# A change to a kernel

A Trainium2 kernel in Tile. Each change is traced through the code before it is run; then its result is given, and at the end why.

## The inputs

From the reference program:

~~~python
D_MODEL = 1024
BATCH = 1
SEQ = 1024
DEPTH = 1
GRID_W = 64
CTX_LEN = 256
D_MIX = D_MODEL
N_GROUPS = 4
D_GROUP = D_MIX // N_GROUPS
CONV_WIDTH = 31
FNET_HEADS = 4
FNET_HEAD_DIM = D_GROUP // FNET_HEADS
NA_HEADS = 4
NA_HEAD_DIM = D_GROUP // NA_HEADS
NA_WIN_ROWS = 8
NA_WIN_COLS = 16
NA_QBLOCK_COLS = 16
NA_KBLOCK_COLS = NA_QBLOCK_COLS + NA_WIN_COLS
SSM_GROUP_CH = 16
SSM_GROUPS = D_GROUP // SSM_GROUP_CH
SSM_STATE = 64
D_FF = 4 * D_MODEL
EPS = 1e-6
COLS_CONV = 2 * D_GROUP
COLS_FNET = D_GROUP
COLS_NA = 3 * D_GROUP
COLS_SSM = D_GROUP
IN_COLS = COLS_CONV + COLS_FNET + COLS_NA + COLS_SSM
kernel_name = "hybrid_parallel_group_dit_block"
_first_inputs = setup_inputs
_narrow_inputs = setup_inputs
~~~

The reference program's inputs, by name, type and shape:

~~~text
x: float32 [1, 1024, 1024]
c: float32 [1, 1024]
ctx: float32 [1, 256, 1024]
c_ctx: float32 [1024]
w_mod: float32 [1, 1024, 6144]
b_mod: float32 [1, 6144]
g_norm_mix: float32 [1, 1024]
w_in: float32 [1, 1024, 1792]
conv_w_dw: float32 [1, 31, 256]
conv_b_dw: float32 [1, 256]
conv_ln_g: float32 [1, 256]
conv_ln_b: float32 [1, 256]
conv_w_pw: float32 [1, 256, 256]
conv_b_pw: float32 [1, 256]
fnet_w: float32 [1, 256, 256]
fnet_b: float32 [1, 256]
na_rpb: float32 [1, 4, 15, 31]
ssm_a_re: float32 [1, 2, 16, 64]
ssm_a_im: float32 [1, 2, 16, 64]
ssm_log_dt: float32 [1, 2, 16]
ssm_b_re: float32 [1, 2, 16, 64, 16]
ssm_b_im: float32 [1, 2, 16, 64, 16]
ssm_c_re: float32 [1, 2, 16, 16, 64]
ssm_c_im: float32 [1, 2, 16, 16, 64]
ssm_d: float32 [1, 256]
ssm_w_glu: float32 [1, 256, 512]
ssm_b_glu: float32 [1, 512]
g_group: float32 [1, 1024]
w_out: float32 [1, 1024, 1024]
b_out: float32 [1, 1024]
g_norm_mlp: float32 [1, 1024]
w_ff1: float32 [1, 1024, 4096]
b_ff1: float32 [1, 4096]
w_ff2: float32 [1, 4096, 1024]
b_ff2: float32 [1, 1024]
g_final: float32 [1024]
~~~

## The kernel

This version passes the check below. Parts that the changes do not touch are left out, as marked.

~~~python
from contextlib import ExitStack
import numpy as np
import concourse.bass as bass
import concourse.tile as tile
from concourse import mybir
F32 = mybir.dt.float32
F32R = mybir.dt.float32r
I32 = mybir.dt.int32
AF = mybir.ActivationFunctionType
ALU = mybir.AluOpType
AX = mybir.AxisListType
PSUM = bass.MemoryType.PSUM
DRAM = bass.MemoryType.DRAM
P = 128
T = 1024
H = 512
TC = 256
EPS = 1e-6
MAGIC = 12582912.0
TWO_PI = 6.2831845
PI_ = 3.14159225
NQ = 190
COLS = {}
# ... lines 24 to 30 left out
NCOLS = _n
CST = {}
# ... lines 33 to 37 left out
NCST = _n
def ap(t, off, pat):
    return bass.AP(tensor=t.tensor, offset=t.offset + off, ap=[list(p) for p in pat])
def body(tc, A, out, dbg=None):
    nc = tc.nc
    V, S, G, PE, SP = nc.vector, nc.scalar, nc.gpsimd, nc.tensor, nc.sync
    dbg = dbg or {}
    NG, NS, NM, NF, NA = False, False, True, False, True
    es = ExitStack()
    def open_pool(name, side=None, space=None, stack=None):
        kw = dict(name=name, bufs=1)
        if space is not None:
            kw["space"] = space
        if side is not None:
            kw["side"] = side
        if space is not DRAM:
            kw["reuse_waits"] = "tile"
        return (stack or es).enter_context(tc.tile_pool(**kw))
    def tap(name, src):
        if name in dbg:
            SP.dma_start(dbg[name], src)
# ... lines 59 to 61 left out
    wts = open_pool("wts", "left", stack=low)
    gv = open_pool("gv", "left", stack=low)
# ... lines 64 to 66 left out
    cur = {}
    def psum_phase(**tags):
        if cur:
            cur["stack"].close()
        cur["stack"] = ExitStack()
        cur["pool"] = open_pool("psum", space=PSUM, stack=cur["stack"])
        cur["tags"] = tags
    def ps_tile(tag, name, n=512):
        return cur["pool"].tile([P, n], F32, name=name, tag=tag, bufs=cur["tags"][tag])
    def mm_tile(name="mm"):
        return ps_tile("mm", name)
    def at_tile(name="at"):
        return ps_tile("at", name)
    psum_phase(mm=2, at=4, gv=1, gn=1)
    cols = const.tile([P, NCOLS], F32, name="cols")
    SP.dma_start(cols, A["cols"])
    ident = const.tile([P, P], F32, name="ident")
    SP.dma_start(ident, A["cst"][:, 0:P])
    cst = clow.tile([P, NCST - P], F32, name="cst")
    SP.dma_start(cst, A["cst"][:, P:])
    def C(name, i=0, n=1):
        o, w = COLS[name]
        return cols[:, o + i:o + i + n]
    def K(name):
        o, w = CST[name]
        return cst[:, o - P:o - P + w]
    inv256 = clow.tile([P, P], F32, name="inv256")
    V.memset(inv256, 1.0 / 256)
    invc = const.tile([P, 2], F32, name="invc")
    V.memset(invc[:, 0:1], 1.0 / 1024)
    V.memset(invc[:, 1:2], 1.0 / 256)
    epsc = const.tile([P, 1], F32, name="epsc")
    V.memset(epsc, EPS)
    mod = const.tile([P, 6, 8, 2], F32, name="mod")
    gsc = const.tile([P, 8, 2], F32, name="gsc")
    gsc2 = const.tile([P, 8], F32, name="gsc2")
    gb2 = const.tile([P, 8], F32, name="gb2")
    sT = clow.tile([P, 8, 32], F32, name="sT")
    V.memset(sT, 0.0)
    cc = C("cc", 0, 16)
    cth = const.tile([P, 16], F32, name="cth")
    S.activation(cth, cc, AF.Tanh, scale=0.5)
    V.scalar_tensor_tensor(sT[:, :, 0:2], cth.rearrange("p (k v) -> p k v", v=2), 1.0,
                           cc.rearrange("p (k v) -> p k v", v=2), ALU.add, ALU.mult)
    def gemv(pool, wm, n, place, pt=None):
        pg = (pt or at_tile)("pg")
        for k in range(8):
            q = k % 4
            PE.matmul(pg[32 * q:32 * q + 32, :n], sT[:, k, :], wm(k), start=k < 4, stop=k >= 4,
                      skip_group_check=True)
        rows = pool.tile([P, n], F32, name="gv_rows", tag="gv_rows", bufs=2)
        S.copy(rows, pg[:, :n])
        pc = (pt or at_tile)("pc")
        for b in range(n // P):
            PE.matmul(pc[:, 2 * b:2 * b + 2], rows[:, b * P:(b + 1) * P], K("sel"), start=True, stop=True)
        for b in range(n // P):
            place(b, pc[:, 2 * b:2 * b + 2])
    def set_mod(t, k, src):
        V.tensor_scalar(mod[:, t, k, :src.shape[-1]], src, 0.5, C("b_mod", t * 8 + k), ALU.mult, ALU.add)
    def rsqrt(pool, src, n, scale=1.0):
        rt = lambda name, dt=F32: pool.tile([P, 4], dt, name=name, tag=name, bufs=2)[:, :n]
# ... lines 128 to 139 left out
    def rstd_col(pool, pt, acc, n, wi, newton=True):
        nb = n // P
        pa = pt("pa")
        for b in range(nb):
            PE.matmul(pa[:, b:b + 1], acc[:, b * P:(b + 1) * P], invc[:, wi:wi + 1], start=True, stop=True)
        if not newton:
            sd = pool.tile([P, 4], F32, name="sd", tag="sd", bufs=2)
            S.activation(sd[:, :nb], pa[:, :nb], AF.Sqrt, bias=epsc)
            rc = pool.tile([P, 4], F32, name="rc", tag="rc", bufs=2)
            V.reciprocal(rc[:, :nb], sd[:, :nb])
            return rc
        return rsqrt(pool, pa[:, :nb], nb)
    def rstd_row(pt, rc, n):
        pb = pt("pb")
        for b in range(n // P):
            PE.matmul(pb[:, b * P:(b + 1) * P], rc[:, b:b + 1].to_broadcast([P, P]), ident, start=True, stop=True)
        return pb
    def rstd_bc(pool, acc, n, wi, pt, newton=True):
        return rstd_row(pt, rstd_col(pool, pt, acc, n, wi, newton), n)
    def sumsq(pool, xs, n, eng=V):
        acc = pool.tile([P, n], F32, name="acc", tag="sqa", bufs=2)
        for k in range(8):
            if k == 0:
                S.activation(acc, xs[k], AF.Square)
            else:
                sq = pool.tile([P, n], F32, name="sq", tag="nt", bufs=3)
                S.activation(sq, xs[k], AF.Square)
                eng.tensor_tensor(acc, acc, sq, ALU.add)
        return acc
    def normchunk(pool, x, n, g, sh, pb, name, tag, hpool):
        t = pool.tile([P, n], F32, name="nt", tag="nt", bufs=3)
        V.scalar_tensor_tensor(t, x, g, pb[:, :n], ALU.mult, ALU.mult)
        nb = 32 if tag == "h" else 16
        hi = hpool.tile([P, n], F32R, name=name + "h", tag=tag, bufs=nb)
        S.activation(hi, t, AF.Identity, bias=sh)
        lo = hpool.tile([P, n], F32R, name=name + "l", tag=tag, bufs=nb)
        V.scalar_tensor_tensor(lo, t, sh, hi.bitcast(F32), ALU.add, ALU.subtract)
        return hi, lo
    def modnorm(pool, acc, xs, n, gcol, scol, name, tag, hpool, order=range(8)):
        pb = rstd_bc(pool, acc, n, 0, at_tile, NM)
        hl_ = {k: normchunk(pool, xs[k], n, gcol(k), scol(k), pb, name, tag, hpool) for k in order}
        return [hl_[k][0] for k in range(8)], [hl_[k][1] for k in range(8)]
    def load_w(src, lo_eng=None, name="w"):
        raw = wts.tile([P, 8, P], F32, name="wraw", tag="wraw", bufs=3)
        SP.dma_start(raw, src)
        hi = wts.tile([P, 8, P], F32R, name="whi", tag="whi", bufs=3)
        S.activation(hi, raw, AF.Copy)
        lo = wts.tile([P, 8, P], F32R, name="wlo", tag="wlo", bufs=3)
        (lo_eng or G).tensor_tensor(lo, raw, hi.bitcast(F32), ALU.subtract)
        return hi, lo
    def mm3(o, pairs):
        n = len(pairs)
        for i, (sh, sl, mh, ml) in enumerate(pairs):
            PE.matmul(o, sh, mh, start=i == 0, stop=False)
            PE.matmul(o, sh, ml, start=False, stop=False)
            PE.matmul(o, sl, mh, start=False, stop=i == n - 1)
    def split(dst_hi, dst_lo, src, lo_eng=None):
        S.activation(dst_hi, src, AF.Copy)
        (lo_eng or G).tensor_tensor(dst_lo, src, dst_hi.bitcast(F32), ALU.subtract)
    def group_norm_d(pool, g, src, dst):
        sq = [pool.tile([P, H], F32, name="gsq", tag="gsq", bufs=2) for _ in range(2)]
        for m in range(2):
            S.activation(sq[m], src[m], AF.Square)
        V.tensor_tensor(sq[0], sq[0], sq[1], ALU.add)
        rs = rstd_bc(pool, sq[0], H, 1, lambda name: ps_tile("gn", name), NG)
        for m in range(2):
            V.scalar_tensor_tensor(src[m], src[m], C("g_group", 2 * g + m), rs, ALU.mult, ALU.mult)
            SP.dma_start(dst[m], src[m])
    qk_d = dram.tile([512, T], F32, name="qk_d")
    kc_d = dram.tile([256, TC], F32, name="kc_d")
    v_d = dram.tile([T, 256], F32, name="v_d")
    vc_d = dram.tile([TC, 256], F32, name="vc_d")
    u_d = dram.tile([2, P, T], F32, name="u_d")
    us_d = dram.tile([256, 8, 160], F32, name="us_d")
    kb = dram.tile([16, 16, 15, 16], F32, name="kb")
    ys_d = dram.tile([256, 8, P], F32, name="ys_d")
    yg_d = dram.tile([2, 2, P, T], F32, name="yg_d")
    st = ExitStack()
    p1 = open_pool("p1", "left", stack=st)
    xt = []
    def load_x(hf):
        x = [p1.tile([P, 2, H], F32, name="x", tag="x", bufs=8) for _ in range(4)]
        for q in range(4):
            SP.dma_start(x[q], A["xT"][:, 2 * q:2 * q + 2, hf * H:(hf + 1) * H])
        xt.append([x[k // 2][:, k % 2, :] for k in range(8)])
    hh, hl = [[], []], [[], []]
    def norm_x(hf, pb, k):
        a_, b_ = normchunk(p1, xt[hf][k], H, gsc[:, k, 0:1], mod[:, 0, k, 0:1], pb, "x", "h", hp)
        hh[hf].append(a_)
        hl[hf].append(b_)
    pbs = []
    for hf in range(2):
        load_x(hf)
        pbs.append(rstd_bc(p1, sumsq(p1, xt[hf], H, (V, G)[hf]), H, 0, at_tile, NS))
    FIRST = (12, 13, 8)
    cw = {}
    def load_wm(k):
        r = [p1.tile([P, 4, 256], F32, name="wm", tag="wm", bufs=3),
             wts.tile([P, 4, 256], F32, name="wm", tag="wraw", bufs=3)]
        for q in range(2):
            SP.dma_start(r[q], A["wmodA"][k][:, 4 * q:4 * q + 4, :])
        return lambda k_: r[k_ // 4][:, k_ % 4, :]
    for k in range(8):
        gemv(p1, load_wm(k), 256, lambda b, src, k=k: set_mod(b, k, src))
        V.tensor_scalar(gsc[:, k, :], mod[:, 1, k, :], 1.0, C("g_mix", k), ALU.add, ALU.mult)
        if k < 3:
            cw[FIRST[k]] = load_w(A["w_in"][FIRST[k]], V)
        for hf in range(2):
            norm_x(hf, pbs[hf], k)
    st.close()
    cts = ExitStack()
    xp = open_pool("ctxp", "left", stack=cts)
    mod_state = [0, None]
    MODS = 16
    gvp = ps_tile("gv", "gvp")
    def mods(n):
        for _ in range(n):
            i, rows = mod_state
            if i < MODS:
                wm = wts.tile([P, 8, P], F32, name="wmB", tag="wraw", bufs=3)
                SP.dma_start(wm, A["wmodB"][i])
                pg = gvp[:, i % 2 * P:i % 2 * P + P]
                for k in range(8):
                    q = k % 4
                    PE.matmul(pg[32 * q:32 * q + 32, :], sT[:, k, :], wm[:, k, :], start=k < 4, stop=k >= 4,
                              skip_group_check=True)
            if rows is not None:
                t, k = divmod(i - 1, 8)
                c0 = 2 * P + 2 * (i - 1)
                PE.matmul(gvp[:, c0:c0 + 2], rows, K("sel"), start=True, stop=True, skip_group_check=True)
                if k == 7:
                    V.scalar_tensor_tensor(mod[:, 2 + t], gvp[:, c0 - 14:c0 + 2].rearrange("p (k v) -> p k v", v=2), 0.5,
                                           C("b_mod", (2 + t) * 8, 8)[:, :, None].to_broadcast([P, 8, 2]),
                                           ALU.mult, ALU.add)
            mod_state[1] = None
            if i < MODS:
                mod_state[0], mod_state[1] = i + 1, gv.tile([P, P], F32, name="gv_rows", tag="gv_rows", bufs=2)
                S.copy(mod_state[1], pg)
    def x_steps(w, hf, done, tag="mm"):
        o = ps_tile(tag, "mm")
        for k in range(8):
            for i, (a_, b_) in enumerate(((w[0], hh), (w[0], hl), (w[1], hh))):
                PE.matmul(o, a_[:, k, :], b_[hf][k], start=k == 0 and i == 0, stop=k == 7 and i == 2)
                yield
        done(o)
    def x_tile(w, hf, tag="mm"):
        r = []
        for _ in x_steps(w, hf, r.append, tag):
            pass
        return r[0]
    def e2_tile(name):
        return xp.tile([P, H], F32, name=name, tag="e2", bufs=4)
    def ev_ssm(m, hf, o):
        t = e2_tile("pS").rearrange("p (j c) -> p j c", j=8)
        S.copy(t[:, ::-1, :], o.rearrange("p (c j) -> p j c", j=8))
        S.dma_start(us_d[m * P:(m + 1) * P, :, 32 + hf * 64:96 + hf * 64], t)
    def ev_k(ti, hf, o):
        t = e2_tile("kt")
        S.copy(t, o)
        S.dma_start(qk_d[(ti - 6) * P:(ti - 5) * P, hf * H:(hf + 1) * H], t)
    def ev_q(ti, hf, o):
        t = qt_[ti][:, hf * H:(hf + 1) * H]
        S.copy(t.rearrange("p (j r c) -> p j r c", j=4, c=16), o.rearrange("p (r j c) -> p j r c", j=4, c=16))
        S.dma_start(qk_d[(ti - 6) * P:(ti - 5) * P, hf * H:(hf + 1) * H], t)
    def ev_u(ti, hf, o):
        t = e2_tile("ut")
        S.copy(t, o)
        S.dma_start(u_d[ti - 4, :, hf * H:(hf + 1) * H], t)
    ctt = []
    for k in range(8):
        ctt.append(xp.tile([P, TC], F32, name="ctt", tag="hc", bufs=16))
        SP.dma_start(ctt[k], A["ctxT"][:, k, :])
    for hf in range(2):
        for ti in FIRST:
            o = x_tile(cw[ti], hf, "gn" if ti == 8 else "mm")
            if ti >= 12:
                ev_ssm(ti - 12, hf, o)
            else:
                ev_k(ti, hf, o)
            if hf == 1:
                mods(2)
    ch, cl = modnorm(xp, sumsq(xp, ctt, TC), ctt, TC,
                     lambda k: gsc[:, k, 1:2], lambda k: mod[:, 0, k, 1:2], "c", "hc", xp)
    def c_tile(w):
        o = mm_tile()
        mm3(o[:, :TC], [(w[0][:, k, :], w[1][:, k, :], ch[k], cl[k]) for k in range(8)])
        return o
    for m in range(2):
        o = c_tile(cw[12 + m])
        pC = xp.tile([P, 8, 32], F32, name="pC", tag="pC", bufs=1)
        S.copy(pC[:, ::-1, :], o[:, :TC].rearrange("p (c j) -> p j c", j=8))
        S.dma_start(us_d[m * P:(m + 1) * P, :, 0:32], pC)
    def k_ctx(ti):
        o = c_tile(cw[ti])
        kc = xp.tile([P, TC], F32, name="kc", tag="pC", bufs=1)
        S.copy(kc, o[:, :TC])
        S.dma_start(kc_d[(ti - 8) * P:(ti - 7) * P, :], kc)
# ... lines 337 to 341 left out
    def tn(name, pool=None):
        return (pool or tp).tile([P, 16], F32, name="t_" + name)
    E_ = G
# ... lines 345 to 347 left out
    def expparts(x, pre):
# ... lines 349 to 358 left out
        ni = tp.tile([P, 16], I32, name="t_" + pre + "i")
# ... lines 360 to 362 left out
    def tt(o, a, b, op, eng=None):
        (eng or E_).tensor_tensor(o, a, b, op)
        return o
    are, aim = C("are", 0, 16), C("aim", 0, 16)
# ... lines 367 to 375 left out
    def frac(x):
        E_.tensor_scalar(kk, x, MAGIC, MAGIC, ALU.add, ALU.subtract)
        tt(x, x, kk, ALU.subtract)
# ... lines 379 to 385 left out
    S.activation(sn, tau, AF.Sin, scale=TWO_PI)
    S.activation(s2, tau, AF.Sin, scale=PI_)
    tt(cm, s2, s2, ALU.mult)
    E_.tensor_scalar(cm, cm, -2.0, 1.0, ALU.mult, ALU.mult)
    pw_r = tp.tile([P, 10, 16], F32, name="pw_r")
    pw_i = tp.tile([P, 10, 16], F32, name="pw_i")
# ... lines 392 to 412 left out
    def cmul(orr, oi, ar_, ai_, br_, bi_, shape, tg, eng, neg_i=False):
        def tmp_():
            if shape is None:
                return sp.tile([P, 2, 160], F32, name="cm", tag="ss", bufs=4).rearrange(
                    "p a b -> p (a b)")[:, :256].rearrange("p (a b) -> p a b", a=16)
            return tp.tile(shape, F32, name="cm", tag=tg, bufs=2)
# ... lines 419 to 428 left out
    def powstep(lo, n, base):
        bc = lambda t: t[:, base, None, :].to_broadcast([P, n, 16])
        cmul(pw_r[:, lo:lo + n, :], pw_i[:, lo:lo + n, :], bc(pw_r), bc(pw_i),
             pw_r[:, lo - base:lo - base + n, :], pw_i[:, lo - base:lo - base + n, :], [P, n, 16], f"pt{n}", E_)
# ... lines 433 to 436 left out
    pa_r = sp.tile([P, 10, 16], F32, name="pa_r")
    pa_i = sp.tile([P, 10, 16], F32, name="pa_i")
    pb_r = sp.tile([P, 8, 16], F32, name="pb_r")
    pb_i = sp.tile([P, 8, 16], F32, name="pb_i")
    for dst, src in ((pa_r, pw_r), (pa_i, pw_i)):
        V.tensor_copy(dst[0:64], src[0:64])
        V.tensor_copy(dst[64:128], src[64:128, ::-1, :])
    for dst, src in ((pb_r, pw_r), (pb_i, pw_i)):
# ... lines 445 to 455 left out
    bn = [sp.tile([P, 2, 160], F32, name="bn", tag="ss", bufs=4).rearrange("p a b -> p (a b)")[:, :256]
          for _ in range(2)]
    cn = sp.tile([P, 2, 256], F32, name="cn")
# ... lines 459 to 463 left out
    bb_r = sp.tile([P, 16, 16], F32, name="bb_r")
    bb_i = sp.tile([P, 16, 16], F32, name="bb_i")
    cmul(bb_r, bb_i, bc16(zr), bc16(zi), b3(bn[0]), b3(bn[1]), None, "ss", G)
    tst.close()
    bm = sp.tile([P, 2, 16, 32], F32, name="bm")
# ... lines 469 to 471 left out
    GB = 2
    NB_ = 16 // GB
# ... lines 474 to 476 left out
    def tmp(name, w, tag):
        return sp2.tile([P, GB, w], F32, name=name, tag=tag, bufs=2)
    def tms(name, w):
        return sp.tile([P, GB, w], F32, name=name, tag="ss", bufs=4)
    cx_ = sp.tile([P, 2, GB, 240], F32, name="cx_")
    G.memset(cx_, 0.0)
    def ssm_setup(b):
# ... lines 484 to 495 left out
        ca = sp.tile([P, 2, GB, 160], F32, name="ca", tag="ca", bufs=3)
# ... lines 497 to 505 left out
        pk = at_tile("pk")
        fw, bw = slice(0, 64), slice(64, 128)
        S.copy(cx_[fw, :, :, 112:240], ca[fw, :, :, 0:128])
        S.copy(cx_[bw, :, :, 0:128], ca[bw, :, :, 32:160])
        for g in range(GB):
            for i in range(2):
                PE.matmul(pk[32 * g:32 * g + 32, 0:240], bm[:, i, g0 + g, :], cx_[:, i, g, :],
                          start=i == 0, stop=i == 1, skip_group_check=True)
        kt_ = sp.tile([32 * GB, 240], F32, name="kt_", tag="kt_", bufs=2)
        S.copy(kt_, pk[:32 * GB, :240])
        V.scalar_tensor_tensor(kt_[:, 112:128], K("idk")[:32 * GB], C("ssm_d", b)[:32 * GB],
                               kt_[:, 112:128], ALU.mult, ALU.add)
        tz = sp.tile([P, GB, P], F32, name="tz", tag="tz", bufs=3)
# ... lines 519 to 522 left out
        wt = sp.tile([P, GB, 2, P], F32, name="wt", tag="wt", bufs=3)
        pt = at_tile("pt")
        for g in range(GB):
            for i in range(2):
                PE.transpose(pt[:, (2 * g + i) * P:(2 * g + i + 1) * P], wn[i][:, g, :], ident)
        S.copy(wt.rearrange("p a b c -> p (a b c)"), pt[:, :2 * GB * P])
        return ca, tz, wt
    def ssm_tables(b):
        g0 = GB * b
        ph, p2 = [sp2.tile([P, GB, NQ], F32, name=n, tag=n, bufs=1) for n in ("ph", "p2")]
# ... lines 533 to 541 left out
        snt = sp2.tile([P, GB, NQ], F32, name="snt", tag="sn", bufs=2)
        cst_ = sp2.tile([P, GB, NQ], F32, name="cst_", tag="cs_", bufs=2)
        S.activation(fl(snt), fl(ph), AF.Sin, scale=-TWO_PI)
        S.activation(fl(p2), fl(ph), AF.Sin, scale=PI_)
# ... lines 546 to 548 left out
    def ssm_main(b, ca, tz, wt, snt, cst_):
        g0 = GB * b
        U = sp2.tile([P, GB, 192], F32, name="U", tag="U", bufs=2)
# ... lines 552 to 554 left out
        Ss = sp2.tile([P, 2, GB, NQ], F32, name="Ss", tag="Ss", bufs=2)
# ... lines 556 to 570 left out
        for i, src in ((0, r1), (1, r3)):
# ... lines 572 to 576 left out
        xs = slice(31, 159)
# ... lines 578 to 584 left out
        py = at_tile("py")
# ... lines 586 to 602 left out
    cw[9] = load_w(A["w_in"][9])
    for hf in range(2):
# ... lines 605 to 607 left out
    for ti in (4, 5):
        w = load_w(A["w_in"][ti])
        for hf in range(2):
# ... lines 611 to 616 left out
    for tb in range(10):
# ... lines 618 to 628 left out
        vt = xp.tile([P, 256], F32, name="vt", tag="vt", bufs=1)
# ... lines 630 to 639 left out
    for m in range(2):
        v = cp.tile([P, T + 30], F32, name=f"cv{m}")
# ... lines 642 to 644 left out
    wdw = cp.tile([P, 62], F32, name="wdw")
    V.tensor_scalar(wdw, C("w_dw", 0, 62), 0.5, None, ALU.mult)
    def conv_in(m):
        w = load_w(A["w_in"][2 + m])
        gth = [cp.tile([P, H], F32, name="cth", tag="csq", bufs=2) for _ in range(2)]
        for hf in range(2):
            S.activation(gth[hf], x_tile(w, hf), AF.Tanh, scale=0.5)
        w = load_w(A["w_in"][m])
        for hf in range(2):
            V.scalar_tensor_tensor(vs[m][:, 15 + hf * H:15 + (hf + 1) * H], gth[hf], 1.0, x_tile(w, hf),
                                   ALU.add, ALU.mult)
# ... lines 656 to 659 left out
    q4 = lambda name, dt=F32: sh.tile([P, T], dt, name=name, tag="q4", bufs=9)
# ... lines 661 to 667 left out
    bg = gp.tile([P, 4], F32, name="bg")
    V.tensor_scalar(bg, C("b_glu", 0, 4), 0.5, None, ALU.mult)
    yv = ap(ys_d, 0, [[T, P], [P * T, 2], [1, T]])
    for hf in range(2):
        sl = slice(hf * H, (hf + 1) * H)
        ysb = h2(q4("ysb"))
        SP.dma_start(ysb, yv[:, :, sl])
# ... lines 675 to 677 left out
        for m in range(2):
            og, oa = at_tile("og"), at_tile("oa")
            for o, c in ((og, 2 + m), (oa, m)):
                cs_ = slice(c * P, (c + 1) * P)
                mm3(o, [(gh[:, k, cs_], glo[:, k, cs_], yh[:, k], yl[:, k]) for k in range(2)])
            th = gp.tile([P, H], F32, name="gth", tag="gth", bufs=4)
            S.activation(th, og, AF.Tanh, scale=0.5, bias=bg[:, 2 + m:3 + m])
            a1 = gp.tile([P, H], F32, name="ga", tag="gsq", bufs=2)
            S.activation(a1, oa, AF.Identity, scale=0.5, bias=bg[:, m:m + 1])
            V.scalar_tensor_tensor(th, th, 1.0, a1, ALU.add, ALU.mult)
            ths.append(th)
# ... lines 689 to 694 left out
    fwr = gp.tile([P, 2, 256], F32, name="fwr", tag="gsq", bufs=2)
    SP.dma_start(fwr, A["w_fnet"])
    fwh = gp.tile([P, 2, 256], F32R, name="fwh")
    fwl = gp.tile([P, 2, 256], F32R, name="fwl")
# ... lines 699 to 718 left out
    pz5 = at_tile("pz5")
    for m in range(2):
        PE.matmul(pz5[0:1, m * P:(m + 1) * P], ut[m][:, H:H + 1], K("bdc"), start=True, stop=True)
    S.copy(z5, pz5[0:1, :256])
    Z = []
    for par in range(2):
        z = q4("Z").rearrange("p (q t c) -> p q t c", q=2, t=2)
        for q in range(2):
            pz = at_tile("pz")
            ts_ = slice(256 * q + par, 256 * q + 256, 2)
            for m in range(2):
                for i, (u, t) in enumerate(((ue, K("bdc")), (uo, K("bds")))):
                    PE.matmul(pz[:, i * 256 + m * P:i * 256 + (m + 1) * P], u[m][:, ts_], t, start=True, stop=True)
            S.copy(z[:, q].rearrange("p a b -> p (a b)"), pz)
        Z.append(z)
    fh, fl_, ws = [], [], []
    for m in range(2):
        ms = slice(m * P, (m + 1) * P)
        pp, pq = at_tile("pp"), at_tile("pq")
        for par in range(2):
            o = pp[:, 256 * par:256 * par + 256]
            for q in range(2):
                PE.matmul(o, Z[par][:, q, 0, ms], dft[0][:, 2 * par + q, :], start=q == 0, stop=par == 1 and q == 1,
# ... lines 742 to 744 left out
        for par in range(2):
            o = pq[:, 256 * par:256 * par + 255 + par]
            for q in range(2):
                PE.matmul(o, Z[par][:, q, 1, ms], dft[1][:, 2 * par + q, 0:255 + par], start=q == 0, stop=q == 1,
# ... lines 749 to 755 left out
        pp, pq = ws[m]
        ws[m] = w = q4("ab")
        S.copy(w[:, 0:H], pp)
        S.copy(w[:, H:T], pq)
    for m in range(2):
        w = ws[m]
        a_, b_ = gp.tile([P, H], F32, name="fa", tag="gsq", bufs=2), gp.tile([P, H], F32, name="fb", tag="gsq", bufs=2)
# ... lines 763 to 780 left out
    for hf in range(2):
        sl = slice(hf * H, (hf + 1) * H)
        yf = q4("yf").rearrange("p (m c) -> p m c", m=2)
        for m in range(2):
            ms = slice(m * P, (m + 1) * P)
            o = at_tile("fo")
            mm3(o, [(fwh[:, k, ms], fwl[:, k, ms], fh[k][:, sl], fl_[k][:, sl]) for k in range(2)])
            S.activation(yf[:, m, :], o, AF.Identity, bias=C("b_fnet", m))
        if "y_f0" in dbg:
# ... lines 790 to 795 left out
    for ti in (6, 7):
        qt_[ti] = q4("qt")
        w = load_w(A["w_in"][ti])
        for hf in range(2):
# ... lines 800 to 802 left out
    vcx = ka.tile([P, 2, 256], F32, name="vcx")
    SP.dma_start(vcx, ap(vc_d, 0, [[256, P], [P * 256, 2], [1, 256]]))
    bts = []
    for jc in range(3):
        bts.append(ka.tile([P, 1024], F32, name=f"bt{jc}"))
        G.memset(bts[jc][:, 384:640], 0.0)
    JC, C0 = (0, 1, 1, 2), (0, 8, 24, 32)
    NU = 32
    heads, windows, state = {}, {}, {}
    unit = lambda n: (n // 16, n // 4 % 4, n % 4)
    def prep_bias(q):
        if q < 8:
            rh, hd = q // 4, q % 4
            windows[q] = ka.tile([P, 12, 48], F32, name="wt_", tag="wt_", bufs=2)
            SP.dma_start(windows[q], A["rpb"][hd, :, 4 - 4 * rh:16 - 4 * rh, :])
# ... lines 818 to 827 left out
        S.activation(qs, qr, AF.Copy, scale=-0.125)
        V.scalar_tensor_tensor(qs[64:128], qr[64:128], -0.125, qs[64:128].bitcast(F32), ALU.mult, ALU.subtract)
        heads[q] = kh, kl, qs
    def prep_values(p, j):
        rh, pr = divmod(p, 2)
        vw = ka.tile([P, 3, P], F32, name="vw", tag="vw", bufs=4)
        for r in range(4):
            SP.dma_start(vw[32 * r:32 * r + 32],
                         ap(v_d, (rh * 256 + r * 64 + C0[j]) * 256 + pr * P, [[256, 32], [4 * 64 * 256, 3], [1, P]]))
        state["vw", p, j] = vw
    def bias(n):
        rh, hd, j = unit(n)
        jc, side = JC[j], hd % 2
        t = bts[jc][:, 640 * side:640 * side + 384].rearrange("p (r c) -> p r c", c=32)
        b0 = (16, 8, 0)[jc]
        G.tensor_tensor(t, K("colm")[:, None, jc * 32:(jc + 1) * 32].to_broadcast([P, 12, 32]),
                        windows[n // 4][:, :, b0:b0 + 32], ALU.subtract)
        G.tensor_tensor(t, t, K("rowm")[:, rh * 12:rh * 12 + 12, None].to_broadcast([P, 12, 32]), ALU.add)
# ... lines 846 to 856 left out
    NP_TAPS = 9
    accs = [None, None]
    def tap_steps(m, hf):
        if hf == 0:
            accs[m] = cp.tile([P, T], F32, name="cacc", tag="c4", bufs=2)
        o_ = hf * H
        acc = accs[m][:, o_:o_ + H]
        w = lambda k: wdw[:, m * 31 + k:m * 31 + k + 1]
        x = lambda k: vs[m][:, o_ + k:o_ + k + H]
        pacc = cp.tile([P, H], F32, name="pacc", tag="csq", bufs=2)
        S.activation(pacc, x(0), AF.Copy, scale=w(0))
        V.tensor_scalar(acc, x(NP_TAPS), w(NP_TAPS), C("b_dw", m), ALU.mult, ALU.add)
        done = 1
        for n, k in enumerate(range(NP_TAPS + 1, 31)):
            if done < NP_TAPS and done * (30 - NP_TAPS) <= n * NP_TAPS:
                t = cp.tile([P, H], F32, name="ptmp", tag="csq", bufs=2)
# ... lines 873 to 881 left out
    for hf in range(2):
# ... lines 883 to 888 left out
    gl.close()
    psum_phase(S=2, T=1, mm=1, ch=1)
    mp = open_pool("mix", "left", stack=cs)
    csq = lambda name, dt=F32: mp.tile([P, H], dt, name=name, tag="lsq", bufs=5)
    X = [[None] * 8, [None] * 8]
    gt1 = lambda k: mod[:, 2, k, 0:1]
    gt2 = lambda k: mod[:, 5, k, 0:1]
    gb1 = const.tile([P, 8], F32, name="gb1")
    V.tensor_tensor(gb1, mod[:, 2, :, 0], C("b_out", 0, 8), ALU.mult)
    def load_res(hf):
        for q in range(4):
            x = resp[hf].tile([P, 2, H], F32, name="X", tag="X", bufs=4)
            SP.dma_start(x, A["xT"][:, 2 * q:2 * q + 2, hf * H:(hf + 1) * H])
            for i in range(2):
                k = 2 * q + i
                X[hf][k] = x[:, i, :]
                V.tensor_scalar(X[hf][k], X[hf][k], gb1[:, k:k + 1], None, ALU.add)
    gt_ = {}
    def g_tiles(g, hf, m):
        gt_[g, hf, m] = [gt_p.tile([P, H], F32R, name=n_, tag="g", bufs=16) for n_ in ("gh", "gl")]
        return gt_[g, hf, m]
    def g_load(g, hf, ms=(0, 1)):
        for m in ms:
            hi, lo = g_tiles(g, hf, m)
            raw = csq("graw")
            if g == 1:
                SP.dma_start(raw, yg_d[0, m, :, hf * H:(hf + 1) * H])
                split(hi, lo, raw, V)
            else:
                raw = raw.rearrange("p (i c) -> p i c", i=8)
                SP.dma_start(raw, yg_d[1, m].rearrange("p (i c) -> p i c", i=8)[:, :, 64 * hf:64 * hf + 64])
                perm = lambda t: t.rearrange("p (c i) -> p i c", i=8)
                split(perm(hi), perm(lo), raw, V)
# ... lines 922 to 935 left out
    def ch_tile(name):
        return ps_tile("ch", name)
    def rstd_steps(pool, sqs, out):
        rc = rstd_col(pool, ch_tile, sqs[0], H, 1, NA)
        yield
        out.append(rstd_row(ch_tile, rc, H))
    lnc = mp.tile([P, 4], F32, name="lnc")
    pwh = mp.tile([P, 2, 256], F32R, name="pwh")
    pwl = mp.tile([P, 2, 256], F32R, name="pwl")
    def ln_setup():
        V.tensor_scalar(lnc[:, 0:2], C("ln_g", 0, 2), 0.5, None, ALU.mult)
        V.tensor_scalar(lnc[:, 2:4], C("ln_b", 0, 2), 0.5, None, ALU.mult)
        pwr = csq("pwr").rearrange("p (k c) -> p k c", k=2)
        SP.dma_start(pwr, A["w_pw"])
        V.tensor_scalar(pwr, pwr, 0.5, None, ALU.mult)
        split(pwh, pwl, pwr)
# ... lines 952 to 1001 left out
    yna = [apool.tile([P, 4, 256], F32, name=f"yna{rh}") for rh in range(2)]
    ssq = apool.tile([P, 2, 4], F32, name="ssq")
    pT = ps_tile("T", "p_t", 1024)
    def na_steps(rh):
        y = yna[rh]
        for j in range(4):
            t = apool.tile([P, 640], F32, name="nsq", tag="ptt", bufs=2)
# ... lines 1009 to 1014 left out
        for m in range(2):
# ... lines 1016 to 1021 left out
            t = apool.tile([P, 640], F32, name="ntk", tag="ptt", bufs=2)[:, :H]
# ... lines 1023 to 1025 left out
    def scores(n):
        rh, hd, j = unit(n)
        kh, kl, qs = heads[n // 4]
        jc, c0, side = JC[j], C0[j], hd % 2
        if j == 0:
            state["st", n // 4] = apool.tile([P, 12], F32, name="st_", tag="st_", bufs=3)
# ... lines 1032 to 1034 left out
        s_ = ps_tile("S", "p_s", 1024)[:, 128 + side * 128:768 + side * 128]
# ... lines 1036 to 1043 left out
        pr_ = apool.tile([P, 640], F32, name="pr_", tag="pr_", bufs=2)
        V.tensor_tensor_reduce(pr_, s_, bts[jc][:, 384 * side:384 * side + 640], scale=1.0, scalar=1e30, op0=ALU.add,
                               op1=ALU.min, accum_out=st_[:, j:j + 1])
        S.activation(pr_, pr_, AF.Exp, scale=-1.0, bias=st_[:, j:j + 1], accum_out=st_[:, 4 + j:5 + j])
# ... lines 1048 to 1054 left out
    def transposes(n):
        pr_ = state["p", n]
        for i in range(5):
            PE.transpose(pT[:, i * P:(i + 1) * P], pr_[:, i * P:(i + 1) * P], ident)
        ptt = apool.tile([P, 640], F32, name="ptt", tag="ptt", bufs=2)
        S.copy(ptt, pT[:, :640])
        state["t", n] = ptt
# ... lines 1062 to 1077 left out
    def bulk_steps():
        yield from w_steps(3, 0)
        yield from w_steps(1, 0)
        yield from w_steps(0, 0)
        yield from w_steps(2, 0)
    def taps():
        for hf in range(2):
            yield from tap_steps(1, hf)
    def mod_steps():
        for i in range(mod_state[0], 32, 2):
            wm = []
            for q in range(2):
                wm.append(wts.tile([P, 8, P], F32, name="wmB", tag="wraw", bufs=3))
                SP.dma_start(wm[q], A["wmodB"][i + q])
            yield
            pg = ch_tile("pg")
            rows = []
            for q in range(2):
# ... lines 1096 to 1099 left out
                rows.append(gv.tile([P, P], F32, name="gv_rows", tag="gv_rows", bufs=2))
                S.copy(rows[q], pg[:, q * P:(q + 1) * P])
            yield
            pc = ch_tile("pc")
# ... lines 1104 to 1109 left out
    GL = {19: (3, 1, (0,)), 21: (3, 1, (1,)), 23: (1, 1, (0,)), 25: (1, 1, (1,))}
# ... lines 1111 to 1114 left out
    TAPS = 9
# ... lines 1116 to 1122 left out
    FILL, START = 6, 4
    def fill(n, it=bulk):
        for _ in range(n):
            next(it, None)
# ... lines 1127 to 1157 left out
    psum_phase(mm=3, at=5)
# ... lines 1159 to 1167 left out
    def mid_norm(hf, pool, tag):
        nh[hf], nl[hf] = mods_of(hf, pool, tag)
        for k in range(8):
            S.activation(X[hf][k], X[hf][k], AF.Identity, bias=gb2[:, k:k + 1])
    ORDER = (6, 7, 2, 3, 0, 1, 4, 5)
    def w_part(o, w, cs_, first, last):
        for c in cs_:
            hi, lo = gt_[c // 2, 1, c % 2]
            PE.matmul(o, w[0][:, c, :], hi, start=first and c == cs_[0], stop=False)
            PE.matmul(o, w[0][:, c, :], lo, start=False, stop=False)
            PE.matmul(o, w[1][:, c, :], hi, start=False, stop=last and c == cs_[-1])
    def w_close(k, o):
        V.scalar_tensor_tensor(X[1][k], o, gt1(k), X[1][k], ALU.mult, ALU.add)
    held = []
# ... lines 1182 to 1189 left out
    for k in range(3, 8):
        w = load_w(A["w_outk"][k])
        o = mm_tile()
        w_part(o, w, ORDER, True, True)
        w_close(k, o)
    mid_norm(0, hm0, "hm")
    mid_norm(1, gt_p, "g")
    tap("xm0", X[0][0])
    NU2 = 16
    def w_split(a, b=None, op=None):
        if b is not None:
            v = wf.tile([P, 4, P], F32, name="ws", tag="ws", bufs=1)
            G.tensor_tensor(v, a, b, op)
            a = v
        hi = wf.tile([P, 4, P], F32R, name="w2h", tag="w2h", bufs=4)
        lo = wf.tile([P, 4, P], F32R, name="w2l", tag="w2l", bufs=4)
        S.activation(hi, a, AF.Copy)
        G.tensor_tensor(lo, a, hi.bitcast(F32), ALU.subtract)
        return hi, lo
    def w1_load(f):
        r = []
        for i in range(2):
            r.append(wf.tile([P, 4, P], F32, name="w1r", tag="w1r", bufs=5))
            SP.dma_start(r[i], A["w_ff1"][f, :, 4 * i:4 * i + 4])
        return r
    def w2_load(u, p):
        t = wf.tile([P, 4, P], F32, name="w2r", tag="w2r", bufs=2)
        SP.dma_start(t, A["w_ff2"][u, p])
        return w_split(t)
    def prod(o, w, b, start=True):
        for k in range(4):
            for i, (a_, m_) in enumerate(((w[0], b[k][0]), (w[0], b[k][1]), (w[1], b[k][0]))):
                PE.matmul(o, a_[:, k, :], m_, start=start and k == 0 and i == 0, stop=k == 3 and i == 2,
                          skip_group_check=True)
    def f_tile():
        return fin.tile([P, H], F32, name="ft", tag="ft", bufs=4)
    def activate(t, f, src=None):
        S.activation(t, t if src is None else src, AF.Relu, bias=C("b_ff1", f))
        S.activation(t, t, AF.Square)
        hi = fin.tile([P, H], F32R, name="fh", tag="fh", bufs=4)
        lo = fin.tile([P, H], F32R, name="fl", tag="fl", bufs=4)
        S.activation(hi, t, AF.Copy)
        V.tensor_tensor(lo, t, hi.bitcast(F32), ALU.subtract)
        return hi, lo
    def ff2(k, hf, w, hid):
        o = mm_tile("f2")
        mm3(o, [(w[0][:, 2 * (k % 2) + f, :], w[1][:, 2 * (k % 2) + f, :], *hid[f, hf]) for f in range(2)])
        x = X[hf][k]
        V.scalar_tensor_tensor(x, o, gt2(k), x, ALU.mult, ALU.add)
    B = lambda hf, k0: [(nh[hf][k], nl[hf][k]) for k in range(k0, k0 + 4)]
    b11, b21, b12, b22 = B(0, 0), B(0, 4), B(1, 0), B(1, 4)
    def combine(a, b, op, eng, pool, tag, n, bank=False):
        r = []
        for k in range(4):
            (ah, al), (bh, bl) = [[t.bitcast(F32) for t in x[k]] for x in (a, b)]
            v = at_tile("cv") if bank else comb.tile([P, H], F32, name="cv", tag="cv", bufs=2)
# ... lines 1246 to 1248 left out
            hi, lo = [pool.tile([P, H], F32R, name="cb", tag=tag, bufs=n) for _ in range(2)]
# ... lines 1250 to 1253 left out
    units, raws = {0: {}, 1: {}}, {}
    def first(u, f, raw, halves):
        w = [w_split(x) for x in raw]
        for hf in halves:
            o = mm_tile()
            for i in range(2):
                prod(o, w[i], ((b11, b21), (b12, b22))[hf][i], start=i == 0)
            units[u][f, hf] = activate(f_tile(), 2 * u + f, o)
    def w1_first(u):
        if u < NU2:
            raws[u] = [w1_load(2 * u + 1)]
    def w1_second(u):
        if u < NU2:
            raws[u].append(w1_load(2 * u))
# ... lines 1268 to 1280 left out
        units[u] = t1, t2, t3, t4, m1
    def tail(u):
        (a21, a22), (a11, a12) = raws.pop(u)
        t1, t2, t3, t4, m1 = units[u]
        hid = {}
        w1_first(u + 1)
        m5 = at_tile("m5")
        prod(m5, w_split(a11, a12, ALU.add), b22)
        V.tensor_tensor(t3, m5, t3, ALU.add)
        hid[0, 1] = activate(t3, 2 * u)
        V.tensor_tensor(t1, t1, m5, ALU.subtract)
        m4 = at_tile("m4")
        prod(m4, w_split(a22), c4)
        V.tensor_tensor(t2, m4, t2, ALU.add)
        hid[1, 0] = activate(t2, 2 * u + 1)
        prod(m1, w_split(a21, a11, ALU.subtract), c6, start=False)
        V.tensor_tensor(t4, m1, t4, ALU.add)
        hid[1, 1] = activate(t4, 2 * u + 1)
        prod(m4, w_split(a12, a22, ALU.subtract), c7, start=False)
        V.tensor_tensor(t1, m4, t1, ALU.add)
        hid[0, 0] = activate(t1, 2 * u)
        w1_second(u + 1)
        units[u] = hid
    def second(u, halves=(1, 0)):
        for p in range(4):
            w = w2_load(u, p)
            for k in (2 * p, 2 * p + 1):
                for hf in halves:
                    ff2(k, hf, w, units[u])
    with tc.manual_schedule(engines={mybir.EngineType.PE}):
# ... lines 1311 to 1328 left out
        w1_second(2)
        for u in range(2, NU2):
            head(u)
            second(u - 1)
            tail(u)
    comb_s.close()
    last = open_pool("last", "left")
    def final(hf):
        pb = rstd_bc(last, acc[hf], H, 0, at_tile, NF)
        for k in range(8):
            x = X[hf][k]
            V.scalar_tensor_tensor(x, x, C("g_final", k), pb, ALU.mult, ALU.mult)
            SP.dma_start(out[:, k, hf * H:(hf + 1) * H], x)
    acc = [last.tile([P, H], F32, name="acc", tag="sqa", bufs=2) for hf in range(2)]
    ws = [w2_load(NU2 - 1, p) for p in range(4)]
    for hf in (1, 0):
        for k in range(8):
            ff2(k, hf, ws[k // 2], units[NU2 - 1])
            x = X[hf][k]
            if k == 0:
                S.activation(acc[hf], x, AF.Square)
            else:
                sq = last.tile([P, H], F32, name="sq", tag="nt", bufs=3)
                S.activation(sq, x, AF.Square)
                V.tensor_tensor(acc[hf], acc[hf], sq, ALU.add)
        final(hf)
    cur["stack"].close()
    es.close()
def _colv(v):
    return np.ascontiguousarray(v.reshape(-1, P).T)
def ssm_d(d):
    o = np.zeros((2, 2, 32, 8), np.float32)
    o[:, :, :16] = d.reshape(8, 2, 16).transpose(1, 2, 0)
    return o.reshape(P, 8)
def prep(inp):
    a = {k: np.asarray(v) for k, v in inp.items()}
    A = {}
# ... lines 1366 to 1368 left out
    wm = a["w_mod"][0].reshape(8, P, 6, 8, P)
# ... lines 1370 to 1402 left out
    A = {k: np.ascontiguousarray(v, dtype=np.float32) for k, v in A.items()}
# ... lines 1404 to 1445 left out
def kernel(**inputs):
    import concourse.bacc as bacc
    from concourse.bass_utils import run_bass_kernel_spmd
    A = prep(inputs)
    nc = bacc.Bacc("TRN2", target_bir_lowering=False, num_devices=1)
    aps = {k: nc.dram_tensor("in_" + k, v.shape, F32, kind="ExternalInput").ap() for k, v in A.items()}
    out = nc.dram_tensor("out_0", (P, 8, T), F32, kind="ExternalOutput").ap()
    with tile.TileContext(nc, schedule_with_timeline_sim=True) as tc:
        body(tc, aps, out)
    r = run_bass_kernel_spmd(nc, [{"in_" + k: v for k, v in A.items()}], core_ids=[0])
    o = np.asarray(r.results[0]["out_0"])
    return np.ascontiguousarray(o.transpose(2, 1, 0).reshape(1, T, 1024))
~~~

## The check

Each version is built for the chip and then run in the instruction-level simulator with its race detector on. The run must end, and the outputs must be finite and agree with the reference within bounds. A version can fail by a data race, a semaphore race, a deadlock, NaN or inf, wrong values, a read of memory that it has not written, or a refusal by the build. The simulator fills memory that was never written with NaN and refuses most reads of bytes that still belong to an earlier tile. Tile gives a tile its slot at its first write; tiles of one tag take their slots in the order in which the code first writes them, while other ready work may be reordered; a deadlock over slots is found when the kernel is built.

## Change 1, to the kernel above

~~~diff
--- before.py
+++ after.py
@@ -42,6 +42,7 @@
     nc = tc.nc
     V, S, G, PE, SP = nc.vector, nc.scalar, nc.gpsimd, nc.tensor, nc.sync
     dbg = dbg or {}
+    X1 = 2
     NG, NS, NM, NF, NA = False, False, True, False, True
     es = ExitStack()
     def open_pool(name, side=None, space=None, stack=None):
@@ -77,7 +78,9 @@
         return ps_tile("mm", name)
     def at_tile(name="at"):
         return ps_tile("at", name)
-    psum_phase(mm=2, at=4, gv=1, gn=1)
+    def st_tile(name="st"):
+        return ps_tile("st", name)
+    psum_phase(mm=2, at=2, st=2, gv=1, gn=1)
     cols = const.tile([P, NCOLS], F32, name="cols")
     SP.dma_start(cols, A["cols"])
     ident = const.tile([P, P], F32, name="ident")
@@ -109,14 +112,14 @@
     V.scalar_tensor_tensor(sT[:, :, 0:2], cth.rearrange("p (k v) -> p k v", v=2), 1.0,
                            cc.rearrange("p (k v) -> p k v", v=2), ALU.add, ALU.mult)
     def gemv(pool, wm, n, place, pt=None):
-        pg = (pt or at_tile)("pg")
+        pg = (pt or st_tile)("pg")
         for k in range(8):
             q = k % 4
             PE.matmul(pg[32 * q:32 * q + 32, :n], sT[:, k, :], wm(k), start=k < 4, stop=k >= 4,
                       skip_group_check=True)
         rows = pool.tile([P, n], F32, name="gv_rows", tag="gv_rows", bufs=2)
         S.copy(rows, pg[:, :n])
-        pc = (pt or at_tile)("pc")
+        pc = (pt or st_tile)("pc")
         for b in range(n // P):
             PE.matmul(pc[:, 2 * b:2 * b + 2], rows[:, b * P:(b + 1) * P], K("sel"), start=True, stop=True)
         for b in range(n // P):
@@ -175,8 +178,8 @@
         lo = hpool.tile([P, n], F32R, name=name + "l", tag=tag, bufs=nb)
         V.scalar_tensor_tensor(lo, t, sh, hi.bitcast(F32), ALU.add, ALU.subtract)
         return hi, lo
-    def modnorm(pool, acc, xs, n, gcol, scol, name, tag, hpool, order=range(8)):
-        pb = rstd_bc(pool, acc, n, 0, at_tile, NM)
+    def modnorm(pool, acc, xs, n, gcol, scol, name, tag, hpool, order=range(8), pt=None):
+        pb = rstd_bc(pool, acc, n, 0, pt or at_tile, NM)
         hl_ = {k: normchunk(pool, xs[k], n, gcol(k), scol(k), pb, name, tag, hpool) for k in order}
         return [hl_[k][0] for k in range(8)], [hl_[k][1] for k in range(8)]
     def load_w(src, lo_eng=None, name="w"):
@@ -227,10 +230,6 @@
         a_, b_ = normchunk(p1, xt[hf][k], H, gsc[:, k, 0:1], mod[:, 0, k, 0:1], pb, "x", "h", hp)
         hh[hf].append(a_)
         hl[hf].append(b_)
-    pbs = []
-    for hf in range(2):
-        load_x(hf)
-        pbs.append(rstd_bc(p1, sumsq(p1, xt[hf], H, (V, G)[hf]), H, 0, at_tile, NS))
     FIRST = (12, 13, 8)
     cw = {}
     def load_wm(k):
@@ -239,19 +238,29 @@
         for q in range(2):
             SP.dma_start(r[q], A["wmodA"][k][:, 4 * q:4 * q + 4, :])
         return lambda k_: r[k_ // 4][:, k_ % 4, :]
+    pbs = []
     for k in range(8):
-        gemv(p1, load_wm(k), 256, lambda b, src, k=k: set_mod(b, k, src))
+        wm = load_wm(k)
+        if k == 0:
+            load_x(0)
+            pbs.append(rstd_bc(p1, sumsq(p1, xt[0], H, V), H, 0, st_tile, NS))
+        gemv(p1, wm, 256, lambda b, src, k=k: set_mod(b, k, src))
         V.tensor_scalar(gsc[:, k, :], mod[:, 1, k, :], 1.0, C("g_mix", k), ALU.add, ALU.mult)
         if k < 3:
             cw[FIRST[k]] = load_w(A["w_in"][FIRST[k]], V)
-        for hf in range(2):
-            norm_x(hf, pbs[hf], k)
+        norm_x(0, pbs[0], k)
+        if k == X1:
+            load_x(1)
+            pbs.append(rstd_bc(p1, sumsq(p1, xt[1], H, G), H, 0, st_tile, NS))
+            for k_ in range(k):
+                norm_x(1, pbs[1], k_)
+        if k >= X1:
+            norm_x(1, pbs[1], k)
     st.close()
     cts = ExitStack()
     xp = open_pool("ctxp", "left", stack=cts)
     mod_state = [0, None]
     MODS = 16
-    gvp = ps_tile("gv", "gvp")
     def mods(n):
         for _ in range(n):
             i, rows = mod_state
@@ -311,15 +320,15 @@
         SP.dma_start(ctt[k], A["ctxT"][:, k, :])
     for hf in range(2):
         for ti in FIRST:
-            o = x_tile(cw[ti], hf, "gn" if ti == 8 else "mm")
+            o = x_tile(cw[ti], hf, (("mm", "gn"), ("at", "gv"))[hf][ti == 8])
             if ti >= 12:
                 ev_ssm(ti - 12, hf, o)
             else:
                 ev_k(ti, hf, o)
-            if hf == 1:
-                mods(2)
+    gvp = ps_tile("gv", "gvp")
+    mods(6)
     ch, cl = modnorm(xp, sumsq(xp, ctt, TC), ctt, TC,
-                     lambda k: gsc[:, k, 1:2], lambda k: mod[:, 0, k, 1:2], "c", "hc", xp)
+                     lambda k: gsc[:, k, 1:2], lambda k: mod[:, 0, k, 1:2], "c", "hc", xp, pt=st_tile)
     def c_tile(w):
         o = mm_tile()
         mm3(o[:, :TC], [(w[0][:, k, :], w[1][:, k, :], ch[k], cl[k]) for k in range(8)])
@@ -503,7 +512,7 @@
         G.tensor_tensor(v4(ca[:, 1]), pax(pa_r), cx(1), ALU.mult)
         G.tensor_tensor(v4(t2), pax(pa_i), cx(0), ALU.mult)
         V.scalar_tensor_tensor(ca[:, 1], ca[:, 1], -1.0, t2, ALU.mult, ALU.subtract)
-        pk = at_tile("pk")
+        pk = st_tile("pk")
         fw, bw = slice(0, 64), slice(64, 128)
         S.copy(cx_[fw, :, :, 112:240], ca[fw, :, :, 0:128])
         S.copy(cx_[bw, :, :, 0:128], ca[bw, :, :, 32:160])
@@ -521,7 +530,7 @@
             SP.dma_start(ap(kb, o_, [[3840, 16], [1, 240]]), kt_[32 * g:32 * g + 16, :])
             SP.dma_start(tz[:, g, :], ap(kb, o_, [[16, 8], [3840, 16], [1, 128]]))
         wt = sp.tile([P, GB, 2, P], F32, name="wt", tag="wt", bufs=3)
-        pt = at_tile("pt")
+        pt = st_tile("pt")
         for g in range(GB):
             for i in range(2):
                 PE.transpose(pt[:, (2 * g + i) * P:(2 * g + i + 1) * P], wn[i][:, g, :], ident)
@@ -676,7 +685,7 @@
         split(yh, yl, ysb, V)
         ths = []
         for m in range(2):
-            og, oa = at_tile("og"), at_tile("oa")
+            og, oa = st_tile("og"), at_tile("oa")
             for o, c in ((og, 2 + m), (oa, m)):
                 cs_ = slice(c * P, (c + 1) * P)
                 mm3(o, [(gh[:, k, cs_], glo[:, k, cs_], yh[:, k], yl[:, k]) for k in range(2)])
@@ -716,7 +725,7 @@
         V.memset(uo[m][:, 0:1], 0.0)
         V.tensor_tensor(ue[m][:, 1:H], ut[m][:, 1:H], ut[m][:, T - 1:H:-1], ALU.add)
         G.tensor_tensor(uo[m][:, 1:H], ut[m][:, 1:H], ut[m][:, T - 1:H:-1], ALU.subtract)
-    pz5 = at_tile("pz5")
+    pz5 = st_tile("pz5")
     for m in range(2):
         PE.matmul(pz5[0:1, m * P:(m + 1) * P], ut[m][:, H:H + 1], K("bdc"), start=True, stop=True)
     S.copy(z5, pz5[0:1, :256])
@@ -724,7 +733,7 @@
     for par in range(2):
         z = q4("Z").rearrange("p (q t c) -> p q t c", q=2, t=2)
         for q in range(2):
-            pz = at_tile("pz")
+            pz = (at_tile, st_tile)[q]("pz")
             ts_ = slice(256 * q + par, 256 * q + 256, 2)
             for m in range(2):
                 for i, (u, t) in enumerate(((ue, K("bdc")), (uo, K("bds")))):
@@ -734,7 +743,7 @@
     fh, fl_, ws = [], [], []
     for m in range(2):
         ms = slice(m * P, (m + 1) * P)
-        pp, pq = at_tile("pp"), at_tile("pq")
+        pp, pq = at_tile("pp"), st_tile("pq")
         for par in range(2):
             o = pp[:, 256 * par:256 * par + 256]
             for q in range(2):
@@ -783,7 +792,7 @@
         yf = q4("yf").rearrange("p (m c) -> p m c", m=2)
         for m in range(2):
             ms = slice(m * P, (m + 1) * P)
-            o = at_tile("fo")
+            o = (at_tile, st_tile)[m]("fo")
             mm3(o, [(fwh[:, k, ms], fwl[:, k, ms], fh[k][:, sl], fl_[k][:, sl]) for k in range(2)])
             S.activation(yf[:, m, :], o, AF.Identity, bias=C("b_fnet", m))
         if "y_f0" in dbg:
@@ -891,6 +900,7 @@
     mp = open_pool("mix", "left", stack=cs)
     csq = lambda name, dt=F32: mp.tile([P, H], dt, name=name, tag="lsq", bufs=5)
     X = [[None] * 8, [None] * 8]
+    pairs_ = [[], []]
     gt1 = lambda k: mod[:, 2, k, 0:1]
     gt2 = lambda k: mod[:, 5, k, 0:1]
     gb1 = const.tile([P, 8], F32, name="gb1")
@@ -898,6 +908,7 @@
     def load_res(hf):
         for q in range(4):
             x = resp[hf].tile([P, 2, H], F32, name="X", tag="X", bufs=4)
+            pairs_[hf].append(x)
             SP.dma_start(x, A["xT"][:, 2 * q:2 * q + 2, hf * H:(hf + 1) * H])
             for i in range(2):
                 k = 2 * q + i
@@ -1196,6 +1207,8 @@
     mid_norm(1, gt_p, "g")
     tap("xm0", X[0][0])
     NU2 = 16
+    ON_V = ((0, 1, 3, 4, 6, 7), (2, 5))
+    SEGS = ((1, 0, 512), (0, 0, 256), (0, 256, 256))
     def w_split(a, b=None, op=None):
         if b is not None:
             v = wf.tile([P, 4, P], F32, name="ws", tag="ws", bufs=1)
@@ -1231,10 +1244,11 @@
         S.activation(hi, t, AF.Copy)
         V.tensor_tensor(lo, t, hi.bitcast(F32), ALU.subtract)
         return hi, lo
-    def ff2(k, hf, w, hid):
-        o = mm_tile("f2")
-        mm3(o, [(w[0][:, 2 * (k % 2) + f, :], w[1][:, 2 * (k % 2) + f, :], *hid[f, hf]) for f in range(2)])
-        x = X[hf][k]
+    def ff2(k, hf, w, hid, c0=0, n=H):
+        o = mm_tile("f2")[:, :n]
+        cs_ = slice(c0, c0 + n)
+        mm3(o, [(w[0][:, 2 * (k % 2) + f, :], w[1][:, 2 * (k % 2) + f, :], *[t[:, cs_] for t in hid[f, hf]]) for f in range(2)])
+        x = X[hf][k][:, cs_]
         V.scalar_tensor_tensor(x, o, gt2(k), x, ALU.mult, ALU.add)
     B = lambda hf, k0: [(nh[hf][k], nl[hf][k]) for k in range(k0, k0 + 4)]
     b11, b21, b12, b22 = B(0, 0), B(0, 4), B(1, 0), B(1, 4)
@@ -1333,25 +1347,36 @@
             tail(u)
     comb_s.close()
     last = open_pool("last", "left")
-    def final(hf):
-        pb = rstd_bc(last, acc[hf], H, 0, at_tile, NF)
+    def final(hf, c0, n, acc):
+        pb = rstd_bc(last, acc, n, 0, at_tile, NF)
+        rb = last.tile([P, H], F32, name="rb", tag="rb", bufs=2)[:, :n]
+        S.copy(rb, pb[:, :n])
         for k in range(8):
-            x = X[hf][k]
-            V.scalar_tensor_tensor(x, x, C("g_final", k), pb, ALU.mult, ALU.mult)
-            SP.dma_start(out[:, k, hf * H:(hf + 1) * H], x)
-    acc = [last.tile([P, H], F32, name="acc", tag="sqa", bufs=2) for hf in range(2)]
+            x = X[hf][k][:, c0:c0 + n]
+            if k in ON_V[c0 + n < H or hf == 1]:
+                V.scalar_tensor_tensor(x, x, C("g_final", k), pb[:, :n], ALU.mult, ALU.mult)
+            else:
+                S.activation(x, x, AF.Copy, scale=C("g_final", k))
+                G.tensor_tensor(x, x, rb, ALU.mult)
+            if k % 2:
+                SP.dma_start(out[:, k - 1:k + 1, hf * H + c0:hf * H + c0 + n], pairs_[hf][k // 2][:, :, c0:c0 + n])
     ws = [w2_load(NU2 - 1, p) for p in range(4)]
-    for hf in (1, 0):
+    todo = []
+    for hf, c0, n in SEGS:
+        acc = last.tile([P, H], F32, name="acc", tag="sqa", bufs=2)[:, :n]
         for k in range(8):
-            ff2(k, hf, ws[k // 2], units[NU2 - 1])
-            x = X[hf][k]
+            ff2(k, hf, ws[k // 2], units[NU2 - 1], c0, n)
+            x = X[hf][k][:, c0:c0 + n]
             if k == 0:
-                S.activation(acc[hf], x, AF.Square)
+                S.activation(acc, x, AF.Square)
             else:
-                sq = last.tile([P, H], F32, name="sq", tag="nt", bufs=3)
+                sq = last.tile([P, H], F32, name="sq", tag="nt", bufs=3)[:, :n]
                 S.activation(sq, x, AF.Square)
-                V.tensor_tensor(acc[hf], acc[hf], sq, ALU.add)
-        final(hf)
+                V.tensor_tensor(acc, acc, sq, ALU.add)
+        if todo:
+            final(*todo.pop())
+        todo.append((hf, c0, n, acc))
+    final(*todo.pop())
     cur["stack"].close()
     es.close()
 def _colv(v):
~~~

### Trace

1. The diff, hunk by hunk.
 - `X1 = 2` is a new constant. `st_tile` and `psum_phase(mm=2, at=2, st=2, gv=1, gn=1)`: tag "at" goes from 4 slots to 2, and tag "st" gets 2.
 - `gemv`: `pg` and `pc` take tag "st" when `pt` is None. `modnorm` gets a `pt` argument.
 - Phase 1: the loop that made `pbs` goes. `load_x(0)` and the first `rstd_bc` move into trip k=0, and `load_x(1)` and the second into trip k=2, both with `st_tile`. `norm_x(1, ...)` is caught up from k=2.
 - `gvp` is made later. The hf=1 `x_tile` results use "at"/"gv", `mods(6)` replaces three `mods(2)`, and the context `modnorm` uses "st".
 - `pk`, `pt`, `og`, `pz5`, `pz` (q=1), `pq` and `fo` (m=1) move to "st".
 - `pairs_` records the X pair tiles. `ON_V`, `SEGS`, a sliced `ff2`, `final(hf, c0, n, acc)` with a new `rb` tile, paired output DMAs, and a `todo` list that delays each `final`.

2. PSUM banks. Each `ps_tile` here is [P, 512] F32, which is 2 KiB, one bank. 2 + 2 + 2 + 1 + 1 = 8 banks. The Trainium skill gives 8 banks per partition in its PSUM page, so the total fits exactly.

3. The "st" tag in phase 1, trip k=0. `wm = load_wm(0)` issues DMAs only. `rstd_bc(p1, sumsq(...), H, 0, st_tile, NS)` calls `rstd_col`, with `pa = pt("pa")`: four matmuls write it and, since NS is False, `S.activation(sd[:, :nb], pa[:, :nb], AF.Sqrt, bias=epsc)` is its only reader. It takes one st slot, say s0, and gives it up after the Sqrt. `rstd_row` makes `pb = pt("pb")`, which takes a free slot, s1 (or s0 if free by then). Call the result pb0. It is appended to `pbs`.

4. Who reads pb0, and until when? `norm_x(0, pbs[0], k)` runs for k = 0..7, and `normchunk` reads it in `V.scalar_tensor_tensor(t, x, g, pb[:, :n], ALU.mult, ALU.mult)`. The last accessor is in trip k=7, so pb0 occupies one st slot until then. No SBUF copy of it is made.

5. Trip k=0, gemv. `pg = (pt or st_tile)("pg")` with no `pt` passed needs the other slot. `S.copy(rows, pg[:, :n])` frees it, then `pc` takes the same slot, and `set_mod` reads it twice on Vector. So with one slot held, pg and pc can take turns in the other, if slots come from a free pool. `V.tensor_scalar(gsc[:, 0, :], mod[:, 1, 0, :], ...)` follows. Trip k=1 is the same. Up to here one free slot is enough.

6. Trip k=2. gemv(2) uses the free slot twice and releases it. Then `if k == X1` holds: `pbs.append(rstd_bc(p1, sumsq(p1, xt[1], H, G), H, 0, st_tile, NS))`. Its `pa` takes the free slot and is released after the Sqrt, and its `pb`, call it pb1, takes that slot. pb1 is read by `norm_x(1, pbs[1], k_)` for 0 and 1, then by `norm_x(1, pbs[1], k)` for k = 2..7. Now pb0 and pb1 hold s0 and s1.

7. Trip k=3. Where does `pg` get a slot? Tag "st" has 2, held by pb0 and pb1. The first write of pg is the first `PE.matmul(pg[...])` of gemv(3), and it needs a release of pb0 or pb1. The release of pb0 depends on all its accessors, the last being `norm_x(0, pbs[0], 7)`. That instruction takes `g = gsc[:, 7, 0:1]`, written by `V.tensor_scalar(gsc[:, 7, :], mod[:, 1, 7, :], ...)`, which needs `mod[:, 1, 7]`, written by `set_mod(1, 7, pc)`, which needs gemv(7). Its pg comes after gemv(3)'s pg in the same tag. pb1 ends with `norm_x(1, pbs[1], 7)` and the same `gsc[:, 7]`.

8. Can reordering open the circle? Ready work may move, but tiles of one tag are first written in code order, and the gsc dependency is a true data dependency. Could gemv(3) run before pb1 takes its slot? No: pb1 is first written earlier in the tag's order. Even without that order, gemv would need a slot while pb1 waits, which the code does not allow. Could gemv use "at"? `(pt or st_tile)` with `gemv(p1, wm, 256, lambda ...)` gives no `pt`. The old code had pb0 and pb1 in two of four "at" slots and left two for gemv, so that split is what disappeared. The two idle "at" slots are never requested in this loop. The circle stands on printed lines alone.

9. Other resources in the loop. "x" has bufs=8 and gets 4 + 4 tiles, so load_x(1) needs no release. "h" has 32 slots for 2 × 8 × 2 = 32 tiles. "sqa" has 2, and two `acc` are made. `hh[1]` is filled 0, 1 and then 2..7, so the index order holds.

10. Projections. hf=1: tiles 12 and 13 take "at" and tile 8 takes "gv", one slot, evacuated by `S.copy(t, o)` in `ev_k`. `gvp` is first written afterwards in `mods(6)`, so the single "gv" slot is free by then. `mods(6)` advances i by 6, as three `mods(2)` did. The context `modnorm` takes pa and pb in "st" and needs no gemv in between, so it closes.

11. Later "st" users. `pk` is read by `S.copy(kt_, ...)` and `pt` by `S.copy(wt...)`: short lives. For `pp`/`pq`, m=0 and m=1 hold two "at" and two "st" slots until the `ws` copies, exactly the counts given. The surrounding lines are partly left out and are not guessed at.

12. Tail. `SEGS` covers hf=1 0..512 and hf=0 in two halves of 256. `todo.pop()` precedes the append, so each segment is finalised once. "sqa" holds two accs: the third is first written in segment 3, before `final` of segment 2, when the acc of segment 1 has been consumed. `ON_V[True]` is (2, 5) and `ON_V[False]` is the longer tuple, both valid. `G.tensor_tensor(x, x, rb, ALU.mult)` has SBUF operands only, as the Trainium skill's GPSIMD page demands, since `rb` was copied from PSUM by Scalar. `pairs_[hf][k // 2]` matches the q order in `load_res`, and the odd-k DMA comes after both members are scaled.

13. Weighing. Steps 9 to 12 show nothing that fails. Step 7 is a wait circle met on every schedule: both "st" slots belong to pb0 and pb1 from trip 2 on, gemv(3) needs one, and both releases lie behind gemv(7). The forecast is a slot deadlock found when the kernel is built, ahead of any run.

Verdict before the run: it deadlocks (chance of passing: 3 in 100).

### Result

The version deadlocked.

~~~text
DeadlockException: Deadlock detected!
Tile wm_415 (needed by I-417, InstDMACopy from kernel.py::239) is waiting for a slot of tag 'wm' (without tag= or offset=, a tile's tag is its name) of pool 'p1' (bufs=3); all of that tag's slots are held by wm_316, wm_349, wm_382.
Tile wm_416 (needed by I-418, InstDMACopy from kernel.py::239) is waiting for a slot of tag 'wraw' of pool 'wts' (bufs=3); all of that tag's slots are held by wm_317, wm_350, wm_383.
Tile pg_320 (needed by I-321, InstMatmult from kernel.py::118) is waiting for a slot of tag 'st' of pool 'psum' (bufs=2); all of that tag's slots are held by pb_153, pb_293.
Tile ws2_1165 (needed by I-1170, InstTensorTensor from kernel.py::503) is waiting for a slot of tag 'ss' of pool 'ssm' (bufs=4); all of that tag's slots are held by wn0_1105, wn0_1162, wn1_1106, wn1_1163.
Tile ca_1398 (needed by I-1401, InstTensorTensor from kernel.py::509) is waiting for a slot of tag 'ca' (without tag= or offset=, a tile's tag is its name) of pool 'ssm' (bufs=3); all of that tag's slots are held by ca_1115, ca_1172, ca_1285.
If the tiles on a line above must be live at the same time, raise bufs= for their tag or give some of them another tag.
  line 1478, in kernel: with tile.TileContext(nc, schedule_with_timeline_sim=True) as tc:
~~~

## Trying a fix

Step 7 found this fault. The message's `pg_320`, needed by I-321 at the `gemv` matmul, waits for tag 'st' (bufs=2) held by `pb_153` and `pb_293`, the step's pb0 and pb1. The repair has to give `gemv` slots outside 'st'; both 'at' slots are idle in that loop.

~~~diff
--- before.py
+++ after.py
@@ -245,5 +245,5 @@
             load_x(0)
             pbs.append(rstd_bc(p1, sumsq(p1, xt[0], H, V), H, 0, st_tile, NS))
-        gemv(p1, wm, 256, lambda b, src, k=k: set_mod(b, k, src))
+        gemv(p1, wm, 256, lambda b, src, k=k: set_mod(b, k, src), at_tile)
         V.tensor_scalar(gsc[:, k, :], mod[:, 1, k, :], 1.0, C("g_mix", k), ALU.add, ALU.mult)
         if k < 3:
~~~

Each `pg` ends at `S.copy(rows, ...)` and each `pc` at `set_mod`, so two 'at' slots serve the gemvs without waiting for a norm, and both `pb` tiles can stay in 'st' through trip 7. The bank total remains 8. The hf=1 projections use 'at' only after the gemvs. The waits on 'wm' and 'wraw' follow from the stalled gemv; those on 'ss' and 'ca' likely do too. What remains is a hidden fault in left-out lines or the new tail. Chance of passing: 88 in 100.

The patched version passed the check.

The run confirms the cure: with the `gemv` tiles in 'at', the build orders every instruction and the check passes; the patched version was not run on a chip. The patch gives up part of the split: `gemv` returns to the tag it had, shared with two hf=1 projections. That the repair "has to give `gemv` slots outside 'st'" was too strong: calling the two `rstd_bc` of the loop with `at_tile`, and leaving `gemv` in 'st', also separates the two kinds of tile, though no run tested it. No run tested the tail's hunks alone.

## Why change 1 failed

A slot stays held until its tile's last access, and tiles of one tag are first written in code order. The first half comes from the code and the message together, the second from the rules printed with the check. Two tiles held until the loop's last trip therefore close a tag of two to the later tiles on which their last reads depend. The old kernel had four "at" slots: two for the `pb` tiles and two for `pg` and `pc`.

On a chip. The build stops while the instructions are being ordered, so no program exists and nothing reaches a chip.

The trace in hindsight. The forecast was right, and by the true cause. Step 7 decided it, built on step 4 (the first `pb` lives to k=7) and step 6 (the second takes the remaining slot in trip 2). One side remark in step 8 is false: without the tag's first-write order, `gemv` of k=3 to 7 could have used the free slot while the second `pb` waited, so the circle rests on that order, which does hold. Recounted: 2+2+2+1+1 = 8 banks, 32 "h" tiles for 32 slots, eight "x" tiles for eight slots, two "pp" and two "pq" for two slots each. The first result leaves the later lines of steps 10 to 12 unsettled; the patched version keeps those lines and passed. Step 11 left the lines around `pp` and `pq` open as unprinted. The trace did not foresee the 'ss' and 'ca' waits; with no edit to those tags, the patched version builds, so they were no separate cause.

To carry over. When a tag is split into smaller ones, count the tiles that stay live together, across a loop's trips too, against the new slot count, and check whether their last reader depends on a later tile of the same tag.
